# A change to a kernel

A Trainium2 kernel in Tile. Each change is traced through the code before it is run; then its result is given, and at the end why.

## The inputs

From the reference program:

~~~python
D_MODEL = 1024
BATCH = 1
SEQ = 512
DEPTH = 1
PLE_DIM = 256
MLA_HEADS = 8
MLA_NOPE_DIM = 64
MLA_ROPE_DIM = 32
MLA_V_DIM = 64
Q_LORA_RANK = 384
KV_LORA_RANK = 256
SB_HEADS = 8
SB_HEAD_DIM = 64
MLA_WIDTH = MLA_HEADS * MLA_V_DIM
SB_WIDTH = SB_HEADS * SB_HEAD_DIM
MIX_WIDTH = MLA_WIDTH + SB_WIDTH
IN_SPLITS = (Q_LORA_RANK,
             Q_LORA_RANK + KV_LORA_RANK,
             Q_LORA_RANK + KV_LORA_RANK + MLA_ROPE_DIM,
             Q_LORA_RANK + KV_LORA_RANK + MLA_ROPE_DIM + SB_WIDTH,
             Q_LORA_RANK + KV_LORA_RANK + MLA_ROPE_DIM + 2 * SB_WIDTH)
IN_COLS = Q_LORA_RANK + KV_LORA_RANK + MLA_ROPE_DIM + 3 * SB_WIDTH
ROPE_THETA = 10000.0
Q_BLOCK = 128
N_EXPERTS = 32
TOP_K = 4
D_FF = 1024
SWIGLU_LIMIT = 7.0
SWIGLU_ALPHA = 1.702
EXPERT_BLOCK = 128
RMS_EPS = 1e-6
MAX_POS_OFFSET = 4096
kernel_name = "hybrid_mla_stickbreak_moe_ple"
_drawn_inputs = setup_inputs
def setup_inputs(seed: int = 0) -> dict:
    key = jax.random.key(seed)
    ks = jax.random.split(key, 24)
    def nrm(k, shape, scale):
        return jax.random.normal(k, shape, jnp.float32) * scale
    def gain(k, shape):
        return 1.0 + 0.05 * jax.random.normal(k, shape, jnp.float32)
    offsets = jax.random.randint(ks[2], (BATCH, 1), 0, MAX_POS_OFFSET, dtype=jnp.int32)
    positions = offsets + jnp.arange(SEQ, dtype=jnp.int32)[None, :]
    return {
        'x': nrm(ks[0], (BATCH, SEQ, D_MODEL), 1.0),
        'p': nrm(ks[1], (DEPTH, BATCH, SEQ, PLE_DIM), 1.0),
        'positions': positions,
        'w_in': nrm(ks[3], (DEPTH, D_MODEL, IN_COLS), D_MODEL ** -0.5),
        'g_attn': gain(ks[4], (DEPTH, D_MODEL)),
        'g_cq': gain(ks[5], (DEPTH, Q_LORA_RANK)),
        'w_uq': nrm(ks[6], (DEPTH, Q_LORA_RANK, MLA_HEADS * (MLA_NOPE_DIM + MLA_ROPE_DIM)), Q_LORA_RANK ** -0.5),
        'g_ckv': gain(ks[7], (DEPTH, KV_LORA_RANK)),
        'w_ukv': nrm(ks[8], (DEPTH, KV_LORA_RANK, MLA_HEADS * (MLA_NOPE_DIM + MLA_V_DIM)), KV_LORA_RANK ** -0.5),
        'g_out_mla': gain(ks[9], (DEPTH, MLA_WIDTH)),
        'g_out_sb': gain(ks[10], (DEPTH, SB_WIDTH)),
        'w_o': nrm(ks[11], (DEPTH, MIX_WIDTH, D_MODEL), MIX_WIDTH ** -0.5),
        'g_moe': gain(ks[12], (DEPTH, D_MODEL)),
        'w_router': nrm(ks[13], (DEPTH, D_MODEL, N_EXPERTS), D_MODEL ** -0.5),
        'b_router': nrm(ks[14], (DEPTH, N_EXPERTS), 0.01),
        'w_gu': nrm(ks[15], (DEPTH, N_EXPERTS, D_MODEL, 2 * D_FF), D_MODEL ** -0.5),
        'b_gu': nrm(ks[16], (DEPTH, N_EXPERTS, 2 * D_FF), 0.01),
        'w_dn': nrm(ks[17], (DEPTH, N_EXPERTS, D_FF, D_MODEL), D_FF ** -0.5),
        'b_dn': nrm(ks[18], (DEPTH, N_EXPERTS, D_MODEL), 0.01),
        'g_ple': gain(ks[19], (DEPTH, D_MODEL)),
        'w_ple_gate': nrm(ks[20], (DEPTH, D_MODEL, D_MODEL), D_MODEL ** -0.5),
        'w_ple_proj': nrm(ks[21], (DEPTH, PLE_DIM, D_MODEL), PLE_DIM ** -0.5),
        'g_final': gain(ks[22], (D_MODEL,)),
    }
def setup_inputs(seed=0):
    import zlib
    import numpy as np
    out = dict(_drawn_inputs(seed))
    spreads = {}
    factors = {'b_router': 2.859, 'b_gu': 8.0, 'b_dn': 8.0, 'g_ple': 8.0}
    for name, (base, spread) in spreads.items():
        noise = np.random.default_rng([zlib.crc32(name.encode()), seed]).standard_normal(out[name].shape)
        drawn = base * np.exp(spread * noise) if base else spread * noise
        out[name] = __import__('jax').numpy.asarray(drawn.astype(out[name].dtype))
    for name, factor in factors.items():
        out[name] = (out[name] * factor).astype(out[name].dtype)
    return out
~~~

## The kernel

This version passes the check below. Parts that the changes do not touch are left out, as marked.

~~~python
import math
from contextlib import ExitStack
import concourse.bass as bass
import concourse.tile as tile
from concourse import mybir
from concourse.bass import ds
from concourse._compat import with_exitstack
F32 = mybir.dt.float32
F16 = mybir.dt.float16
BF16 = mybir.dt.bfloat16
I32 = mybir.dt.int32
U32 = mybir.dt.uint32
AF = mybir.ActivationFunctionType
OP = mybir.AluOpType
AX = mybir.AxisListType
PSUM = bass.MemoryType.PSUM
P = 128
D = 1024
SEQ = 512
NT = SEQ // P
KD = D // P
NE = 32
TOPK = 4
EPS = 1e-6
SW = 256.0
SX = 16.0
S = SW * SX
NEG = -1.0e30
CAPS = [128, 128] + [128] * 4 + [112] * 2 + [96] * 4 + [80] * 6 + [72] * 2 + [64] * 12
MAXBLK = 48
SHIFT = 1200
RUNS = [0, 1]
for _i in range(15):
    RUNS += [2 + _i, 31 - _i]
@with_exitstack
def hybrid_layer(ctx: ExitStack, tc: tile.TileContext, x, p, positions, w_in, g_attn, g_cq, w_uq, g_ckv,
                 w_ukv, g_out_mla, g_out_sb, w_o, g_moe, w_router, b_router, w_gu, b_gu, w_dn, b_dn,
                 g_ple, w_ple_gate, w_ple_proj, g_final, out):
    nc = tc.nc
    V, A, G, PE, SY = nc.vector, nc.scalar, nc.gpsimd, nc.tensor, nc.sync
    def bc(ap, n):
        return ap.to_broadcast(n)
# ... lines 43 to 46 left out
    cst = ctx.enter_context(tc.tile_pool(name="cst", bufs=1))
    rawp = ctx.enter_context(tc.tile_pool(name="rawp", bufs=2))
    hlp = ctx.enter_context(tc.tile_pool(name="hlp", bufs=2))
    small = ctx.enter_context(tc.tile_pool(name="small", bufs=2))
    s8p = ctx.enter_context(tc.tile_pool(name="s8p", bufs=2, reuse_waits="tile"))
    rm = ctx.enter_context(tc.tile_pool(name="rm", bufs=1, reuse_waits="tile"))
    att = ExitStack()
    T16 = 6
    ap_ = att.enter_context(tc.tile_pool(name="att", bufs=1, reuse_waits="tile"))
    po = att.enter_context(tc.tile_pool(name="po", bufs=2, space=PSUM, reuse_waits="tile"))
    pz = att.enter_context(tc.tile_pool(name="pz", bufs=2, space=PSUM, reuse_waits="tile"))
    pm = att.enter_context(tc.tile_pool(name="pm", bufs=2, space=PSUM, reuse_waits="tile"))
    def tmp32():
        return ap_.tile([P, 512], F32, name="t32", tag="t32", bufs=6)
    def load(name, ap, kk, n, eng=None, pool=None):
        r = (pool or rawp).tile([P, 4096], F32, name="raw", tag="raw")
        v = r[:, :kk * n].rearrange("p (k n) -> p k n", k=kk)
        if ap is not None:
            (eng or SY).dma_start(v, ap)
        return v
    def split_pieces(v, n):
        t = hlp.tile([P, 2, 4096], F16, name="whl", tag="raw")
        hv, lv = (t[:, q].rearrange("p (k n) -> p k n", k=v.shape[1]) for q in range(2))
        w = v.shape[2] // n
        for m in range(n):
            q = slice(m * w, (m + 1) * w)
            A.activation(hv[:, :, q], v[:, :, q], AF.Copy, scale=SW)
            V.scalar_tensor_tensor(lv[:, :, q], v[:, :, q], SW, hv[:, :, q], op0=OP.mult, op1=OP.subtract)
        return hv, lv
    def split(v, scales=None, pool=None):
        kk, n = v.shape[1], v.shape[2]
        t = (pool or hlp).tile([P, 2, 4096], F16, name="whl", tag="raw")
        hv, lv = (t[:, q, :kk * n].rearrange("p (k n) -> p k n", k=kk) for q in range(2))
        if scales is None:
            for k in range(0, kk, -(-kk // 2)):
                q = slice(k, min(kk, k + -(-kk // 2)))
                A.activation(hv[:, q], v[:, q], AF.Copy, scale=SW)
                V.scalar_tensor_tensor(lv[:, q], v[:, q], SW, hv[:, q], op0=OP.mult, op1=OP.subtract)
        else:
            for k in range(kk):
                A.activation(hv[:, k], v[:, k], AF.Copy, scale=scales[:, k:k + 1])
                V.scalar_tensor_tensor(lv[:, k], v[:, k], scales[:, k:k + 1], hv[:, k], op0=OP.mult,
                                       op1=OP.subtract)
        return hv, lv
    def kview(ap):
        return ap.rearrange("(k p) f -> p k f", p=P)
    acc = cst.tile([P, NT, D], F32, name="acc")
# ... lines 94 to 100 left out
    posi = ap_.tile([NT, 2 * P], I32, name="posi", tag="t16h", bufs=T16)[:, :P]
# ... lines 102 to 106 left out
    for name, g in (("attn", g_attn), ("cq", g_cq), ("ckv", g_ckv), ("om", g_out_mla), ("os", g_out_sb),
# ... lines 108 to 111 left out
        r0 += n
    G.iota(jp, pattern=[[1, P]], base=0, channel_multiplier=-1, allow_small_or_imprecise_dtypes=True)
    identf = cst.tile([P, P], F32, name="identf")
    V.tensor_scalar(identf, jp, 0.0, None, op0=OP.is_equal)
    ident = cst.tile([P, P], F16, name="ident")
    V.tensor_copy(ident, identf)
    identb = ap_.tile([P, P], BF16, name="identb")
    V.tensor_copy(identb, identf)
    cmask = ap_.tile([P, P], BF16, name="cmask")
    V.tensor_scalar(cmask, jp, 0.0, NEG, op0=OP.is_gt, op1=OP.mult)
    smask = ap_.tile([P, P], BF16, name="smask")
    V.tensor_scalar(smask, jp, 0.0, NEG, op0=OP.is_le, op1=OP.mult)
    ntri = ap_.tile([P, P], F16, name="ntri")
    V.tensor_scalar(ntri, jp, 0.0, -1.0, op0=OP.is_le, op1=OP.mult)
    nones = cst.tile([P, P], F16, name="nones")
    V.memset(nones, -1.0)
    onesm = cst.tile([P, P], F16, name="onesm")
    V.memset(onesm, 1.0)
    before = cst.tile([P, P], F16, name="before")
    V.tensor_scalar(before, jp, 0.0, None, op0=OP.is_gt)
    slots = cst.tile([P, P], F16, name="slots")
    G.iota(slots, pattern=[[1, P]], base=-SHIFT, channel_multiplier=0, allow_small_or_imprecise_dtypes=True)
    slotf = cst.tile([P, P], F32, name="slotf")
    G.iota(slotf, pattern=[[1, P]], base=0, channel_multiplier=0, allow_small_or_imprecise_dtypes=True)
    pcol = cst.tile([P, 1], F32, name="pcol")
    G.iota(pcol, pattern=[[0, 1]], base=0, channel_multiplier=1, allow_small_or_imprecise_dtypes=True)
    mhalf = cst.tile([P, 8], F32, name="mhalf")
    G.memset(mhalf, -0.5)
    freq = ap_.tile([P, 16], F32, name="freq")
# ... lines 141 to 144 left out
    def rstd_of(ss, n, mul=1.0, name="rs"):
        w = ss.shape[1]
        r = small.tile([P, w], F32, name=name, bufs=4)
        G.tensor_scalar(r, ss, 1.0 / n, EPS, op0=OP.mult, op1=OP.add)
        G.tensor_tensor(r, r, mhalf[:, :w], op=OP.pow)
        if mul != 1.0:
            G.tensor_scalar(r, r, mul, None, op0=OP.mult)
        return r
    def hl(hi, lo, src, scale):
        A.activation(hi, src, AF.Copy, scale=scale)
        V.scalar_tensor_tensor(lo, src, scale, hi, op0=OP.mult, op1=OP.subtract)
    def mm3(ps, ah, al, bh, bl, first, last):
        PE.matmul(ps, ah, bh, start=first, stop=False, skip_group_check=True)
        PE.matmul(ps, ah, bl, start=False, stop=False, skip_group_check=True)
        PE.matmul(ps, al, bh, start=False, stop=last, skip_group_check=True)
    def mmp(name="mm"):
        return pm.tile([P, 512], F32, name=name, tag="mm")
    def ptp():
        return mmp("tp")
    gps = mmp()
    PE.transpose(gps[:, :r0], rows[:r0], identf[:r0, :r0])
    gx = cst.tile([P, 48], F32, name="gx")
    V.tensor_scalar(gx[:, :r0], gps[:, :r0], SX, None, op0=OP.mult)
    gw = cst.tile([P, 48], F32, name="gw")
    V.tensor_scalar(gw[:, :r0], gps[:, :r0], SW, None, op0=OP.mult)
    def gc(name, t=None):
        a, n = gcol[name]
        return (gx if t is None else t)[:, a:a + n]
# ... lines 173 to 175 left out
    post = small.tile([P, NT], F32, name="post")
# ... lines 177 to 181 left out
    MAGIC = 12582912.0
# ... lines 183 to 187 left out
    for c in (c1, c2, c3):
        V.scalar_tensor_tensor(ang, nrd, -c, ang, op0=OP.mult, op1=OP.add)
    V.tensor_scalar(ang, ang, math.pi, -math.pi, op0=OP.min, op1=OP.max)
    sin_t = ap_.tile([P, NT, 16], F32, name="sin_t")
    A.activation(sin_t, ang, AF.Sin)
    V.scalar_tensor_tensor(ang, ang, -1.0, ang, op0=OP.mult, op1=OP.max)
    V.tensor_scalar(ang, ang, -1.0, math.pi / 2, op0=OP.mult, op1=OP.add)
    cos_t = ap_.tile([P, NT, 16], F32, name="cos_t")
    sin_i = A.activation(cos_t, ang, AF.Sin)
    junk = cst.tile([P, D], BF16, name="junk")
    epsc = cst.tile([P, 1], F32, name="epsc")
    V.memset(epsc, EPS)
    xs2 = [s8p.tile([P, 2, D], F32, name="xs", tag="s8") for _ in range(2)]
    xs = [xs2[i // 2][:, i % 2] for i in range(NT)]
    for i in range(NT):
        ss = small.tile([P, 1], F32, name="ss", bufs=4)
        A.activation(junk, acc[:, i], AF.Square, accum_out=ss)
        sq_ = A.activation(ss, ss, AF.Sqrt, scale=1.0 / D, bias=epsc)
        r = small.tile([P, 1], F32, name="rx", bufs=4)
# ... lines 207 to 209 left out
    for dep in (sq_, sin_i):
        tc.add_manual_dep(pl_.ins, dep.ins.name, mybir.DependencyInfo(mybir.DependencyClass.NoSync,
                          mybir.DependencyReason.DATA), reason="table order")
    uTh = ap_.tile([P, KD, SEQ], F16, name="uTh", tag="t8", bufs=2)
    uTl = ap_.tile([P, KD, SEQ], F16, name="uTl", tag="t8", bufs=2)
# ... lines 215 to 219 left out
    sqh = s8p.tile([P, 8, SEQ], F16, name="sqh", tag="s8")
    sql = s8p.tile([P, 8, SEQ], F16, name="sql", tag="s8")
    def sb_unit(w, off, m, scale):
        ps = mmp()
        for k in range(KD):
            mm3(ps, w[0][:, k, m * P:(m + 1) * P], w[1][:, k, m * P:(m + 1) * P], uTh[:, k], uTl[:, k],
                k == 0, k == KD - 1)
        hl(sqh[:, off + m], sql[:, off + m], ps, scale / S)
    def tok_proj(ps, ah, al, w, c0, c1):
        kk = w[0].shape[1]
        for k in range(kk):
            mm3(ps, ah[:, k], al[:, k], w[0][:, k, c0:c1], w[1][:, k, c0:c1], k == 0, k == kk - 1)
    def tk(t, i):
        return t[:, :, i * P:(i + 1) * P]
    vsh = ap_.tile([P, NT, 512], F16, name="vsh", tag="vs", bufs=2)
    vsl = ap_.tile([P, NT, 512], F16, name="vsl", tag="vs", bufs=2)
    def vs_unit(i, w):
        ps = mmp()
        tok_proj(ps, tk(uTh, i), tk(uTl, i), w, 0, 512)
        hl(vsh[:, i], vsl[:, i], ps, SX / S)
    cqh = ap_.tile([P, 3, SEQ], F16, name="cqh")
    cql = ap_.tile([P, 3, SEQ], F16, name="cql")
    ckh = ap_.tile([P, 2, SEQ], F16, name="ckh", tag="m2", bufs=2)
    ckl = ap_.tile([P, 2, SEQ], F16, name="ckl", tag="m2", bufs=2)
    kr = ap_.tile([P, NT, 32], F32, name="kr")
    def c_unit(i, w, n, nr, th, tl):
        ps = mmp()
        tok_proj(ps[:, :n + nr], tk(uTh, i), tk(uTl, i), w, 0, n + nr)
        ss = small.tile([P, 1], F32, name="ssc", bufs=4)
        cs = ap_.tile([P, 384], F32, name="cs", tag="cs", bufs=3)
        A.activation(cs[:, :n], ps[:, :n], AF.Copy, scale=1.0 / S)
        A.activation(junk[:, :n], ps[:, :n], AF.Square, scale=1.0 / S, accum_out=ss)
        r = rstd_of(ss, n)
        V.tensor_scalar(cs[:, :n], cs[:, :n], r, None, op0=OP.mult)
        if nr:
            V.tensor_scalar(kr[:, i], ps[:, n:n + nr], 1.0 / S, None, op0=OP.mult)
            rope(kr[:, i:i + 1], i, 1)
        def rest():
            tp = ptp()
            for k in range(n // P):
                PE.transpose(tp[:, k * P:(k + 1) * P], cs[:, k * P:(k + 1) * P], identf)
            hl(tk(th, i), tk(tl, i), tp[:, :n].rearrange("p (k t) -> p k t", t=P), SX)
        return rest
    def rope(x12, i, h):
        cb = cos_t[:, i:i + 1].to_broadcast([P, h, 16])
        sb = sin_t[:, i:i + 1].to_broadcast([P, h, 16])
        t = small.tile([P, 2, 8, 16], F32, name="rt")
        x1, x2 = x12[:, :, :16], x12[:, :, 16:]
        t1, t2 = t[:, 0, :h], t[:, 1, :h]
        V.tensor_tensor(t1, x2, sb, op=OP.mult)
        V.tensor_tensor(t2, x1, sb, op=OP.mult)
        V.tensor_tensor(x1, x1, cb, op=OP.mult)
        V.tensor_tensor(x2, x2, cb, op=OP.mult)
        V.tensor_tensor(x1, x1, t1, op=OP.subtract)
        V.tensor_tensor(x2, x2, t2, op=OP.add)
    wrt = ap_.tile([P, KD, NE], F32, name="wrt")
    SY.dma_start(wrt, kview(w_router[0]))
    brt = ap_.tile([P, NE], F32, name="brt")
    SY.dma_start(brt, b_router.to_broadcast([P, NE]))
    rmoe = ap_.tile([P, NT], F32, name="rmoe")
    M16 = rm.tile([P, NT, NE], F16, name="M16")
    posf = rm.tile([P, NT, NE], F32, name="posm")
    X3 = rm.tile([P, NT, 3, NE], F16, name="X3")
    btab = rm.tile([64, 2 * D], F16, name="btab")
    uhl, gmb = [], None
    erow = rm.tile([96, 3, NE], F32, name="erow")
    ecol = rm.tile([96, 1], F32, name="ecol")
    permbd = rm.tile([96, 3, NE], F16, name="permbd")
    st256 = rm.tile([64, 2], F16, name="st256")
# ... lines 289 to 301 left out
    def bias_l():
        later["bgr"] = load("bgu", None, 1, 2 * D)[:, 0]
        for q in range(2):
            SY.dma_start(later["bgr"][q * 32:(q + 1) * 32], b_gu)
    def bias_w():
        b = later["bgr"]
        for c in range(0, 2 * D, 512):
            t = ap_.tile([P, 512], F16, name="bth", tag="t16h", bufs=T16)[32:64]
            A.activation(btab[0:32, c:c + 512], b[0:32, c:c + 512], AF.Copy, scale=SX)
            A.activation(t, b[32:64, c:c + 512], AF.Copy, scale=SX)
            V.scalar_tensor_tensor(btab[32:64, c:c + 512], b[32:64, c:c + 512], SX, t, op0=OP.mult, op1=OP.subtract)
    wq = {}
    vmh = ap_.tile([P, NT, 512], F16, name="vmh")
    vml = ap_.tile([P, NT, 512], F16, name="vml")
    kT = {}
    def head_transposes(t, th, tl):
        for g in range(2):
            ps = ptp()
            for h in range(4):
                PE.transpose(ps[:96, h * P:(h + 1) * P], t[:, g * 4 + h], identf)
            hl(th[:, g * 4:(g + 1) * 4], tl[:, g * 4:(g + 1) * 4],
               ps[:96].rearrange("p (h t) -> p h t", h=4), SX)
    def kv_unit(i):
        if i == 0:
            kT[0] = ap_.tile([P, 8, SEQ], F16, name="kTh", tag="t8", bufs=2)
            kT[1] = ap_.tile([P, 8, SEQ], F16, name="kTl", tag="t8", bufs=2)
        t = ap_.tile([P, 8, 96], F32, name="kt", tag="qkt", bufs=2)
# ... lines 329 to 338 left out
    qT = [ap_.tile([P, 8, SEQ], F16, name=n_) for n_ in ("qTh", "qTl")]
    def q_unit(i):
        t = ap_.tile([P, 8, 96], F32, name="qt", tag="qkt", bufs=2)
        for hg in range(2):
            ps = mmp()
            tok_proj(ps[:, :384], tk(cqh, i), tk(cql, i), wq["q"], hg * 384, (hg + 1) * 384)
            A.activation(t[:, hg * 4:(hg + 1) * 4], ps[:, :384].rearrange("p (h c) -> p h c", h=4), AF.Copy,
                         scale=1.0 / S)
        rope(t[:, :, 64:], i, 8)
        later["q", i] = lambda: head_transposes(t, tk(qT[0][:96], i), tk(qT[1][:96], i))
    def tmp16():
        return (ap_.tile([P, 512], F16, name="t16h", tag="t16h", bufs=T16),
                ap_.tile([P, 512], F16, name="t16l", tag="t16l", bufs=T16))
    def sb_stages(i, hs, o):
# ... lines 353 to 355 left out
        def blk(t, n, j):
            c = (n * (i + 1) + j) * P
            return t[:, c:c + P]
        def scores():
            z = pz.tile([P, 512], F32, name="z", tag="z")
            first = True
            for n, h in enumerate(hs):
                pp = slice((h % 2) * 64, (h % 2) * 64 + 64)
                for j in range(i + 1):
                    k_ = slice(j * P, (j + 1) * P)
                    mm3(blk(z, n, j), sqh[pp, 4 + h // 2, k_], sql[pp, 4 + h // 2, k_], sqh[pp, h // 2, q_],
                        sql[pp, h // 2, q_], first, False)
                    first = False
                PE.matmul(blk(z, n, i), identb, smask, start=False, stop=True, skip_group_check=True)
            st["z"] = z
        def soft():
            t = tmp32()[:, :w]
            zz = st["z"][:, :w]
            A.activation(t, zz, AF.Abs)
            A.activation(t, t, AF.Exp, scale=-1.0)
            A.activation(t, t, AF.Ln, bias=1.0)
            V.scalar_tensor_tensor(t, zz, 0.0, t, op0=OP.max, op1=OP.add)
            sh, sl = tmp16()
            V.tensor_copy(sh[:, :w], t)
            V.tensor_tensor(sl[:, :w], t, sh[:, :w], op=OP.subtract)
            st["s"] = sh, sl
        def sums():
            for n in range(len(hs)):
                for j in range(i + 1):
                    for jj in range(j, i + 1):
                        for s_ in st["s"]:
                            PE.matmul(blk(st["z"], n, j), ntri if jj == j else nones, blk(s_, n, jj), start=False,
                                      stop=jj == i, skip_group_check=True)
        def probs():
            t = tmp32()[:, :w]
            A.activation(t, st["z"][:, :w], AF.Exp)
            ah, al = tmp16()
            A.activation(ah[:, :w], t, AF.Copy, scale=1024.0)
            V.scalar_tensor_tensor(al[:, :w], t, 1024.0, ah[:, :w], op0=OP.mult, op1=OP.subtract)
            st["a"] = ah, al
        def pv():
            ah, al = st["a"]
            for n, h in enumerate(hs):
                for j in range(i + 1):
                    mm3(o()[:, h], blk(ah, n, j), blk(al, n, j), vsh[:, j, h * 64:(h + 1) * 64],
                        vsl[:, j, h * 64:(h + 1) * 64], j == 0, j == i)
        return scores, soft, sums, probs, pv
    mla_scale = 96 ** -0.5
    def mla_stages(i, hs, o, rsum):
        n = (i + 1) * P
        w = len(hs) * n
        st = {}
        def scores():
            qh, ql = (tk(t_, i) for t_ in qT)
            ps = pz.tile([P, 512], F32, name="s", tag="s")
            for m, h in enumerate(hs):
                r = ps[:, m * n:(m + 1) * n]
                mm3(r, qh[:96, h], ql[:96, h], kT[0][:96, h, :n], kT[1][:96, h, :n], True, False)
                PE.matmul(r[:, n - P:], identb, cmask, start=False, stop=True, skip_group_check=True)
            st["s"] = ps
        def soft():
            ps = st["s"]
            mx = small.tile([P, 4], F32, name="mx", bufs=4)
            V.tensor_reduce(mx[:, :len(hs)], ps[:, :w].rearrange("p (m n) -> p m n", n=n), axis=AX.X, op=OP.max)
            sc = mla_scale / (SX * SX)
            V.tensor_scalar(mx[:, :len(hs)], mx[:, :len(hs)], -sc, None, op0=OP.mult)
            pt = tmp32()
            for m, h in enumerate(hs):
                A.activation(pt[:, m * n:(m + 1) * n], ps[:, m * n:(m + 1) * n], AF.Exp, scale=sc,
                             bias=mx[:, m:m + 1], accum_out=rsum()[:, h:h + 1])
            st["p"] = pt
        def transposes():
            for c in range(0, w, P):
                PE.transpose(st["s"][:, c:c + P], st["p"][:, c:c + P], identf)
        def parts():
            st["h"] = tmp16()
            hl(st["h"][0][:, :w], st["h"][1][:, :w], st["s"][:, :w], 1024.0)
        def pv():
            ph, pl = st["h"]
            for m, h in enumerate(hs):
                for j in range(i + 1):
                    c = m * n + j * P
                    mm3(o()[:, h], ph[:, c:c + P], pl[:, c:c + P], vmh[:, j, h * 64:(h + 1) * 64],
                        vml[:, j, h * 64:(h + 1) * 64], j == 0, j == i)
        return scores, soft, transposes, parts, pv
    def units(i):
        g = {3: 1, 2: 1, 1: 2, 0: 4}[i]
        if g > 1:
            return [list(range(a + b, a + b + 2 * g, 2)) for b in range(0, 8, 2 * g) for a in range(2)]
        return [[h] for h in range(8)]
    mT = {}
    dense = []
    def fill(ns):
        while dense and ns > 0:
            c, f = dense.pop(0)
            f()
            ns -= c
    acco, rs_t = {}, {}
    def acc_o(i, g):
        if (i, g) not in acco:
            acco[i, g] = po.tile([P, 8, 64], F32, name="o%d" % g, tag="o")
        return acco[i, g]
    def rsum_of(i):
        if i not in rs_t:
            rs_t[i] = small.tile([P, 8], F32, name="rsum", bufs=3)
        return rs_t[i]
    def group_out(i, g):
        ps = acco.pop((i, g))
        o = ap_.tile([P, 512], F32, name="o", tag="qkt", bufs=2)
        if g == 0:
            rsum = rs_t.pop(i)
            rr = small.tile([P, 8], F32, name="rr")
# ... lines 468 to 473 left out
        ss = small.tile([P, 1], F32, name="sso", bufs=4)
# ... lines 475 to 477 left out
        def rest():
            if i not in mT:
                mT[i] = (ap_.tile([P, KD, P], F16, name="mTh", tag="m2", bufs=2),
                         ap_.tile([P, KD, P], F16, name="mTl", tag="m2", bufs=2))
            tp = ptp()
            for k in range(4):
                PE.transpose(tp[:, k * P:(k + 1) * P], o[:, k * P:(k + 1) * P], identf)
            hl(mT[i][0][:, g * 4:(g + 1) * 4], mT[i][1][:, g * 4:(g + 1) * 4],
               tp.rearrange("p (k t) -> p k t", k=4), SX)
        return rest
    def wo_unit(i, n):
        ps = mmp()
        tok_proj(ps, *mT[i], wq["o", n], 0, 512)
        V.scalar_tensor_tensor(acc[:, i, n * 512:(n + 1) * 512], ps, 1.0 / S, acc[:, i, n * 512:(n + 1) * 512],
                               op0=OP.mult, op1=OP.add)
    def route_a(i):
        ss = small.tile([P, 1], F32, name="ssm", bufs=4)
# ... lines 495 to 498 left out
        for q in range(2):
# ... lines 500 to 507 left out
            hT.append(t)
        later["h", i] = hT
    def route_b(i):
        hT = later.pop(("h", i))
        ps = mmp()
        for k in range(KD):
            PE.matmul(ps[:, :NE], hT[k // 4][:, (k % 4) * P:(k % 4 + 1) * P], wrt[:, k], start=k == 0, stop=k == KD - 1)
        lg = small.tile([P, NE], F32, name="lg")
        V.scalar_tensor_tensor(lg, ps[:, :NE], rmoe[:, i:i + 1], brt, op0=OP.mult, op1=OP.add)
        t8 = small.tile([P, 8], F32, name="t8v")
        i8 = small.tile([P, 8], U32, name="i8v")
        V.max(t8, lg)
        V.max_index(i8, t8, lg)
        idf = small.tile([P, 4], F32, name="idf")
        V.tensor_copy(idf, i8[:, :4])
        eq = small.tile([P, 4, NE], F32, name="eq", bufs=1)
        V.tensor_tensor(eq, slotf[:, :NE].rearrange("p (o e) -> p o e", o=1).to_broadcast([P, 4, NE]),
                        idf.rearrange("p (k o) -> p k o", o=1).to_broadcast([P, 4, NE]), op=OP.is_equal)
        with nc.allow_low_precision(reason="zeros and one 1"):
            V.tensor_reduce(M16[:, i], eq.rearrange("p k e -> p e k"), axis=AX.X, op=OP.add)
        for ii in range(NT - 1, i - 1, -1):
            PE.matmul(ps[:, NE:2 * NE], before if ii == i else onesm, M16[:, ii], start=ii == NT - 1, stop=ii == i)
        V.scalar_tensor_tensor(posf[:, i], M16[:, i], -float(SHIFT), ps[:, NE:2 * NE], op0=OP.mult, op1=OP.add)
        def gates():
            nmx = small.tile([P, 1], F32, name="nmx")
            V.tensor_scalar(nmx, t8[:, 0:1], -1.0 / SX, None, op0=OP.mult)
            ex = small.tile([P, NE], F32, name="ex")
            A.activation(ex, lg, AF.Exp, scale=1.0 / SX, bias=nmx)
            V.tensor_tensor(ex, ex, M16[:, i], op=OP.mult)
            gs = small.tile([P, 1], F32, name="gs")
            V.tensor_reduce(gs, ex, axis=AX.X, op=OP.add)
            V.reciprocal(gs, gs)
            V.tensor_scalar(gs, gs, SX, None, op0=OP.mult)
            hl(X3[:, i, 0], X3[:, i, 1], ex, gs)
        return gates
    def u_parts(i, q):
        c = slice(q * 512, (q + 1) * 512)
        un = tmp32()
        V.scalar_tensor_tensor(un, acc[:, i, c], rmoe[:, i:i + 1], gmb[:, c], op0=OP.mult, op1=OP.mult)
        hl(uhl[0][:, i, c], uhl[1][:, i, c], un, SX)
    def run_units(us, ns):
        n = len(us)
        for k in range(n + 2):
            now = us[k] if k < n else []
# ... lines 552 to 561 left out
            fill(ns)
            for u in old:
                u[4]()
    def chunk_loads(reg):
        if isinstance(reg, int):
            gu, dn = w_gu[reg], w_dn[reg]
        else:
            gu = w_gu[ds(reg, 1)].rearrange("o d f -> (o d) f")
            dn = w_dn[ds(reg, 1)].rearrange("o d f -> (o d) f")
        gv, dv = kview(gu), kview(dn)
        r = []
        for q in (0, 2, 1, 3):
            r.append(lambda pool=None, q=q: load("gu", gv[:, :, q * 512:(q + 1) * 512], KD, 512, pool=pool))
        for q in range(2):
            r.append(lambda pool=None, q=q: load("dn", dv[:, q * 4:(q + 1) * 4], 4, D, pool=pool))
        return r
# ... lines 578 to 582 left out
    def load_chunk(s_, q):
        if s_ not in loaders:
            reg = s_ if s_ < 2 else SY.value_load(order[0:1, s_:s_ + 1], min_val=0, max_val=NE - 1)
            loaders[s_] = chunk_loads(reg)
        return loaders[s_][q](pool=raw2 if nld % 4 >= 2 else rawp)
    jobs = [(s_, q) for s_ in RUNS for q in range(6)] + [("t", q) for q in range(3)]
    raws, parts = {}, {}
    nld, nsp, nhl = 0, 0, 0
    RUN, AHEAD = 4, 2
    order = rm.tile([1, NE], I32, name="order")
    raw2 = None
    def issue(upto):
        nonlocal nld
        while nld < min(upto, len(jobs)):
            raws[jobs[nld]] = load_chunk(*jobs[nld])
            nld += 1
    w_qs = split_pieces(r_qs, 4)
    r_ks = load("ks", wiv[:, :, 1184:1696], KD, 512)
# ... lines 601 to 609 left out
        vs_unit(i, w_vs)
    w_cq = split(r_cq)
    r_ckv = load("ckv", wiv[:, :, 384:672], KD, 288)
    later = {}
    def c_first(i, w, n, nr, th, tl):
        later[i, n] = c_unit(i, w, n, nr, th, tl)
    def ckv_w():
        later["w"] = split(r_ckv)
        later["r_uq"] = load("uq", kview(w_uq), 3, 768)
    def uq_w():
        wq["kv"] = split(later["r_ukv"], gc("ckv", gw))
        wq["q"] = split(later["r_uq"], gc("cq", gw))
    def ukv_l():
        later["r_ukv"] = load("ukv", kview(w_ukv), 2, 1024)
    for i in range(NT):
        dense.append((3900, lambda i=i: c_first(i, w_cq, 384, 0, cqh, cql)))
        if i == 1:
            dense.append((0, ckv_w))
        if i:
            dense.append((200, lambda i=i: later[i - 1, 384]()))
    dense.append((0, ukv_l))
    for i in range(NT):
        dense.append((2900, lambda i=i: c_first(i, later["w"], 256, 32, ckh, ckl)))
        dense.append((200, (lambda i=i: later[i - 1, 256]()) if i else (lambda: later[3, 384]())))
        if i == 0:
            dense.append((0, uq_w))
    dense.append((200, lambda: later[3, 256]()))
    for i in range(NT):
        dense.append((2600, lambda i=i: kv_unit(i)))
        dense.append((400, lambda i=i: later["k", i]()))
    dense.append((2900, lambda: q_unit(3)))
    dense.append((400, lambda: later["q", 3]()))
    def sb_units(i):
        return [sb_stages(i, hs, lambda: acc_o(i, 1)) for hs in units(i)]
    def mla_units(i):
        return [mla_stages(i, hs, lambda: acc_o(i, 0), lambda: rsum_of(i)) for hs in units(i)]
    def zipped(a, b):
        n = max(len(a), len(b))
        r = []
        for k in range(n):
            r.append(a[k * len(a) // n:(k + 1) * len(a) // n] + b[k * len(b) // n:(k + 1) * len(b) // n])
        return r
    def wo_split(n):
        wq["o", n] = split(later["r_wo", n], gw[:, gcol["om"][0]:gcol["om"][0] + 8])
    run_units([[u] for u in sb_units(3)], 6200)
    fill(1e9)
    def wo_load(n):
        later["r_wo", n] = load("wo%d" % n, kview(w_o)[:, :, n * 512:(n + 1) * 512], KD, 512)
    bias_l()
    wo_load(0)
    dense.append((0, bias_w))
    dense.append((0, lambda: wo_load(1)))
    for i in (2, 1, 0):
        dense.append((2900, lambda i=i: q_unit(i)))
        dense.append((400, lambda i=i: later["q", i]()))
    dense.append((0, router_w))
    rest = [group_out(3, 1)]
    run_units(zipped(mla_units(3), sb_units(2)), 1300)
    fill(1e9)
    def route(i):
        later["g", i] = route_b(i)
    for i in (3, 2, 1, 0):
        rest.append(group_out(i, 0))
# ... lines 673 to 676 left out
        if i == 1:
            gmb = ap_.tile([P, D], F32, name="gmb", tag="vs", bufs=2)
            SY.dma_start(gmb, g_moe[0:1].to_broadcast([P, D]))
            uhl += [s8p.tile([P, NT, D], F16, name=n_, tag="s8") for n_ in ("uh", "ul")]
# ... lines 681 to 691 left out
        if i:
            dense.append((0, lambda i=i: later["g", i]()))
            rest = [group_out(i - 1, 1)]
            us = zipped(mla_units(i - 1), sb_units(i - 2) if i > 1 else [])
            run_units(us, 11000 / (len(us) + 2))
    fill(1e9)
    for q in range(2):
        u_parts(0, q)
    later["g", 0]()
    att.close()
    moe = ExitStack()
    raw2 = ctx.enter_context(tc.tile_pool(name="raw2", bufs=2, reuse_waits="tile"))
    hl2 = ctx.enter_context(tc.tile_pool(name="hl2", bufs=1, reuse_waits="tile"))
    mp = mk = moe.enter_context(tc.tile_pool(name="moe", bufs=1, reuse_waits="tile"))
    ph_ = moe.enter_context(tc.tile_pool(name="ph", bufs=4, space=PSUM, reuse_waits="tile"))
    py_ = moe.enter_context(tc.tile_pool(name="py", bufs=2, space=PSUM, reuse_waits="tile"))
    pg_ = moe.enter_context(tc.tile_pool(name="pg", bufs=2, space=PSUM, reuse_waits="tile"))
    uh, ul = uhl
    issue(RUN)
    def pg(name="pg"):
        return pg_.tile([P, 512], F32, name=name, tag="pg")
    slots2 = mk.tile([P, P], F16, name="slots2")
    G.iota(slots2.rearrange("p (a s) -> p a s", a=2), pattern=[[0, 2], [1, 64]], base=-SHIFT, channel_multiplier=0,
           allow_small_or_imprecise_dtypes=True)
    XT = mk.tile([96, NT, P], F16, name="XT")
    XS = mk.tile([P, NT, 3, NE], F16, name="XS")
    XP = mk.tile([P, NT, NE], F32, name="XP")
    perm256 = mk.tile([64, NE], F16, name="perm256")
    perm1 = mk.tile([96, NE], F16, name="perm1")
    eid = mk.tile([NE, 2], F16, name="eid")
    srt = mk.tile([P, 2, NE], F32, name="srt")
    def sort_rank():
        M3 = mk.tile([P, NT, 3, NE], F16, name="M3")
# ... lines 725 to 731 left out
        krow = mk.tile([96, NE], F32, name="krow")
        V.scalar_tensor_tensor(krow, cps[:96, :NE], 32.0, erow[:, 0], op0=OP.mult, op1=OP.add)
        kcol = mk.tile([96, 1], F32, name="kcol")
# ... lines 735 to 737 left out
        gtm = mk.tile([96, NE], F32, name="gtm")
        rank = mk.tile([96, 1], F32, name="rank")
# ... lines 740 to 746 left out
    def sort_cols():
        xps = pg_.tile([P, 1024], F16, name="xps", tag="pg")
        for i in range(NT):
            PE.transpose(xps[:96, i * P:(i + 1) * P], X3[:, i].rearrange("p a e -> p (a e)"), ident)
        V.tensor_copy(XT.rearrange("q i t -> q (i t)"), xps[:96, :SEQ])
        sps = pg()
        PE.matmul(sps[:, 0:NE], eid[:, 0:1].to_broadcast([NE, P]), perm1[:NE], start=True, stop=True)
        PE.matmul(sps[:, NE:2 * NE], eid[:, 1:2].to_broadcast([NE, P]), perm1[:NE], start=True, stop=True)
        V.tensor_copy(order, sps[0:1, :NE])
        V.tensor_copy(srt.rearrange("p a s -> p (a s)"), sps[:, :2 * NE])
    def sort_perm():
        xs_ps = pg()
        for i in range(NT):
            PE.matmul(xs_ps[:, i * 96:(i + 1) * 96], XT[:, i], permbd.rearrange("q a s -> q (a s)"), start=True,
                      stop=True)
        V.tensor_copy(XS.rearrange("p i a s -> p (i a s)"), xs_ps[:, :NT * 96])
        V.tensor_copy(XP, xs_ps[:, :NT * 96].rearrange("p (i a s) -> p i a s", i=NT, a=3)[:, :, 2])
    tot = mk.tile([1, 1], I32, name="tot")
    binfo = mk.tile([P, 3], F32, name="binfo")
    bstart = mk.tile([P, MAXBLK], F32, name="bstart")
    bint = mk.tile([1, 2, MAXBLK], I32, name="bint")
    def over_blocks():
        caps = mk.tile([P, NE], F32, name="caps")
        s0 = 0
        while s0 < NE:
            s1 = s0
            while s1 < NE and CAPS[s1] == CAPS[s0]:
                s1 += 1
            G.memset(caps[:, s0:s1], float(CAPS[s0]))
            s0 = s1
        over = mk.tile([P, NE], F32, name="over")
        nb = mk.tile([P, NE], F32, name="nb")
        tb = mk.tile([P, NE], F32, name="tb")
# ... lines 780 to 784 left out
        cb = mk.tile([P, NE], F32, name="cb")
        zr = mk.tile([P, NE], F32, name="zr")
# ... lines 787 to 789 left out
        bpos = mk.tile([P, 1], F32, name="bpos")
        V.tensor_scalar(tb, cb, pcol, None, op0=OP.is_le)
        V.tensor_reduce(bpos, tb, axis=AX.X, op=OP.add)
        boh = mk.tile([P, NE], F32, name="boh")
        V.tensor_scalar(boh, slotf[:, :NE], bpos, None, op0=OP.is_equal)
        fs = mk.tile([P, NE], F32, name="fs")
# ... lines 796 to 803 left out
    def over_rows():
        bps = pg()
        for a in range(3):
            PE.transpose(bps[:, a * P:(a + 1) * P], binfo[:, a:a + 1].to_broadcast([P, P]), identf)
        V.tensor_copy(bstart, bps[:, 2 * P:2 * P + MAXBLK])
        for a in range(2):
            V.tensor_scalar(bint[:, a], bps[0:1, a * P:a * P + MAXBLK], 31.0, None, op0=OP.min)
    bdr = [mp.tile([P, 512], F32, name="bdr", tag="yh", bufs=4)[:64] for _ in range(2)]
    for n in range(2):
        for q in range(2):
            SY.dma_start(bdr[n][q * 32:(q + 1) * 32], b_dn[:, n * 512:(n + 1) * 512])
    bdh, bdl = (mp.tile([P, D], F16, name="bd", tag="yl", bufs=4)[:64] for _ in range(2))
    def bias_parts():
        for n in range(2):
            hl(bdh[:, n * 512:(n + 1) * 512], bdl[:, n * 512:(n + 1) * 512], bdr[n], SW)
    def bias_down(tiles):
        for i in tiles:
            for n in range(2):
                ps = pg()
                for q, b_ in enumerate((bdh, bdl)):
                    PE.matmul(ps, XT[:64, i], b_[:, n * 512:(n + 1) * 512], start=q == 0, stop=q == 1)
                V.scalar_tensor_tensor(acc[:, i, n * 512:(n + 1) * 512], ps, 1.0 / S,
                                       acc[:, i, n * 512:(n + 1) * 512], op0=OP.mult, op1=OP.add)
    def onehots(pos, c, dup):
        oh = mp.tile([P, NT, P], F16, name="oh", bufs=2)
        cc = 2 * c if dup else c
        for i in range(NT):
            V.tensor_scalar(oh[:, i, :cc], slots2[:, :cc] if dup else slots[:, :c], pos(i), None, op0=OP.is_equal)
        return oh
    def gather(oh, gate, c, dup, parts=True):
        cc = 2 * c if dup else c
        if parts:
            xT = mp.tile([P, 2, KD, P], F16, name="xT", tag="xT", bufs=2)
        else:
            xT = mp.tile([P, KD, P], F32, name="xTf", tag="xT", bufs=2)
        for n in range(2 if parts else 1):
            us = (uhl[n],) if parts else uhl
            for q in range(2):
                ps = pg()
                for k in range(4):
                    for j, u_ in enumerate(us):
                        for i in range(NT):
                            PE.matmul(ps[:, k * c:(k + 1) * c], u_[:, i, (q * 4 + k) * P:(q * 4 + k + 1) * P],
                                      oh[:, i, :c], start=i == 0 and j == 0, stop=i == NT - 1 and j == len(us) - 1)
                A.activation((xT[:, n] if parts else xT)[:, q * 4:(q + 1) * 4, :c],
                             ps[:, :4 * c].rearrange("p (k c) -> p k c", k=4), AF.Copy, scale=1.0 if parts else SW)
# ... lines 850 to 852 left out
        gcl = mp.tile([P, 1], F32, name="gcl", bufs=2)
        t2 = mp.tile([P, 2], F32, name="t2", bufs=2)
        V.tensor_scalar(t2[:cc], ps[:cc, 0:2], 1.0 / (SX * SW), None, op0=OP.mult)
        V.tensor_tensor(gcl[:cc], t2[:cc, 0:1], t2[:cc, 1:2], op=OP.add)
        tp = pg_.tile([P, 1024], F16, name="ohT_ps", tag="pg")
        for i in range(NT):
            PE.transpose(tp[:cc, i * P:(i + 1) * P], oh[:, i, :cc], ident)
        ohT = mp.tile([P, SEQ], F16, name="ohT", bufs=4)
        A.activation(ohT[:cc], tp[:cc, :SEQ], AF.Copy)
        return xT, gcl, ohT
    def up_half(wg, wl_, xT, brow, j, c):
        hs = []
        for off, get in ((0, wg), (D, wl_)):
            w = get()
            ps = ph_.tile([P, 512], F32, name="hps", tag="ph")
            for m in range(4):
                o = ps[:, m * c:(m + 1) * c]
                col = off + j * 512 + m * P
                PE.matmul(o, btab[:, col:col + P], brow.to_broadcast([64, c]), start=True, stop=False)
                f = slice(m * P, (m + 1) * P)
                for k in range(KD):
# ... lines 874 to 881 left out
        glu = mp.tile([P, 512], F32, name="glu", bufs=1)
        sg = mp.tile([P, 512], F32, name="sg", bufs=1)
        ln = mp.tile([P, 512], F32, name="ln", bufs=2)
        n = 4 * c
        V.tensor_scalar(glu[:, :n], hs[0], 1.0 / S, 7.0, op0=OP.mult, op1=OP.min)
        A.activation(sg[:, :n], glu[:, :n], AF.Sigmoid, scale=1.702)
        V.tensor_scalar(ln[:, :n], hs[1], 7.0 * S, -7.0 * S, op0=OP.min, op1=OP.max)
        V.scalar_tensor_tensor(ln[:, :n], ln[:, :n], S, glu[:, :n], op0=OP.add, op1=OP.mult)
        V.tensor_tensor(ln[:, :n], ln[:, :n], sg[:, :n], op=OP.mult)
        return ln[:, :n].rearrange("p (m c) -> p m c", m=4)
    def act_split(lv, c):
        t = mp.tile([P, 4, 2, P], F16, name="acts", bufs=2)
        w = c if c <= 64 else P
        ah, al = t[:, :, 0, :c], t[:, :, 1, :c]
        if c <= 64:
            t = t.rearrange("p m a c -> p m (a c)")
            ah, al = t[:, :, :c], t[:, :, c:2 * c]
        hl(ah, al, lv, SX / S)
        return (t[:, :, :2 * c] if c <= 64 else None), ah, al
    def down(y, act, raw, w, j, c, last):
        for m in range(4):
            for n in range(2):
                first, end = j == 0 and m == 0, last and m == 3
                cols = slice(n * 512, (n + 1) * 512)
                if w is None:
                    PE.matmul(y[n][:c], act[:, m], raw[:, m, cols], start=first, stop=end, skip_group_check=True)
                    continue
                both, ah, al = act
                if both is None:
                    mm3(y[n][:c], ah[:, m], al[:, m], w[0][:, m, cols], w[1][:, m, cols], first, end)
                else:
                    PE.matmul(y[n][:2 * c], both[:, m], w[0][:, m, cols], start=first, stop=end,
                              skip_group_check=True)
                    PE.matmul(y[n][:c], ah[:, m], w[1][:, m, cols], start=False, stop=end, skip_group_check=True)
    def y_out(y, gcl, c):
        yh = mp.tile([P, D], F16, name="yh", tag="yh", bufs=4)
        yl = mp.tile([P, D], F16, name="yl", tag="yl", bufs=4)
        for n in range(2):
            s_ = slice(n * 512, (n + 1) * 512)
            A.activation(yh[:c, s_], y[n][:c], AF.Copy, scale=gcl[:c])
            V.scalar_tensor_tensor(yl[:c, s_], y[n][:c], gcl[:c], yh[:c, s_], op0=OP.mult, op1=OP.subtract)
        return yh, yl
    def combine(group):
        for i in range(NT):
            for n in range(2):
                ps = pg()
                last = len(group) - 1
                for e, (yh, yl, ohT, c) in enumerate(group):
                    for q, y_ in enumerate((yh, yl)):
                        PE.matmul(ps, ohT[:c, i * P:(i + 1) * P], y_[:c, n * 512:(n + 1) * 512],
                                  start=e == 0 and q == 0, stop=e == last and q == 1)
                V.scalar_tensor_tensor(acc[:, i, n * 512:(n + 1) * 512], ps, 1.0 / SX,
                                       acc[:, i, n * 512:(n + 1) * 512], op0=OP.mult, op1=OP.add)
    def overflow():
        nover = nc.values_load(tot[0:1, 0:1], min_val=0, max_val=MAXBLK)
        with tc.For_i(0, nover, 1) as b:
            lds = chunk_loads(SY.value_load(bint[0:1, 1, ds(b, 1)], min_val=0, max_val=NE - 1))
            rp = V.value_load(bint[0:1, 0, ds(b, 1)], min_val=0, max_val=NE - 1)
            xc = mp.tile([P, NT, 1], F32, name="xc")
            V.tensor_copy(xc, XP[:, :, ds(rp, 1)])
            st = mp.tile([P, 1], F32, name="st")
            V.tensor_copy(st, bstart[:, ds(b, 1)])
            V.tensor_scalar(xc, xc, st, None, op0=OP.subtract)
            gt = mp.tile([P, NT, 2], F16, name="gt")
            for q in range(2):
                V.tensor_copy(gt[:, :, q:q + 1], XS[:, :, q, ds(rp, 1)])
            br = mp.tile([64, 1], F16, name="br")
# ... lines 949 to 952 left out
            y = [py_.tile([P, 512], F32, name="y", tag="py") for _ in range(2)]
# ... lines 954 to 956 left out
    NATIVE = [c < 128 for c in CAPS]
    def advance(upto):
        nonlocal nsp, nhl
        while nsp <= min(upto, len(jobs) - 1):
            issue(nsp + RUN)
            j = jobs[nsp]
            if j[1] == 5 and NATIVE[j[0]]:
                parts[j] = None
            else:
                parts[j] = split(raws[j], pool=hl2 if nhl % 3 == 2 else hlp)
                nhl += 1
            nsp += 1
    def take(s_, q):
        advance(jobs.index((s_, q)) + AHEAD)
        return parts.pop((s_, q))
    def prep(s_, between=None):
        c = CAPS[s_]
        pos = posf if s_ < 2 else XP
        oh = onehots(lambda i: pos[:, i, s_:s_ + 1], c, c <= 64)
        if between is not None:
            between()
        X_ = X3 if s_ < 2 else XS
        return gather(oh, lambda i: X_[:, i, 0:2, s_], c, c <= 64)
    def at(ns_, k):
        for f in extra.pop((ns_, k), ()):
            f()
    extra = {(0, 0): [sort_rank], (0, 1): [sort_cols], (0, 2): [sort_perm, bias_parts],
             (0, 3): [over_blocks], (1, 0): [over_rows, lambda: bias_down((0, 1))], (1, 1): [lambda: bias_down((2, 3))],
             (1, 4): [overflow]}
    group = []
    nxt = prep(0, lambda: advance(0))
    at(0, 0)
    for ns_, s_ in enumerate(RUNS):
# ... lines 990 to 997 left out
        if ns_ + 1 < NE:
            nxt = prep(RUNS[ns_ + 1])
        y = [py_.tile([P, 512], F32, name="y", tag="py") for _ in range(2)]
        for j in range(2):
# ... lines 1002 to 1005 left out
        group.append(y_out(y, gcl, cc) + (ohT, cc))
        if len(group) == 2:
            combine(group)
            group = []
# ... lines 1010 to 1013 left out
    tp_ = ctx.enter_context(tc.tile_pool(name="tail", bufs=1, reuse_waits="tile"))
    pt_ = ctx.enter_context(tc.tile_pool(name="pt", bufs=4, space=PSUM, reuse_waits="tile"))
    def tps_(name="tp"):
        return pt_.tile([P, 512], F32, name=name, tag="tp")
    pin = tp_.tile([P, NT, 256], F32, name="pin")
    A.dma_start(pin, p.rearrange("(i p) d -> p i d", p=P))
    gfb = tp_.tile([P, D], F32, name="gfb")
    A.dma_start(gfb, g_final.rearrange("(o d) -> o d", o=1).to_broadcast([P, D]))
    pTh = tp_.tile([P, 2, SEQ], F16, name="pTh")
    pTl = tp_.tile([P, 2, SEQ], F16, name="pTl")
# ... lines 1024 to 1029 left out
    pp_ = tp_.tile([P, NT, D], F32, name="pp")
# ... lines 1031 to 1036 left out
    hs_ = tp_.tile([P, NT, D], F32, name="hs")
    for i in range(NT):
        ss = small.tile([P, 1], F32, name="ss", bufs=4)
# ... lines 1040 to 1042 left out
    gTh = s8p.tile([P, KD, SEQ], F16, name="gTh", tag="s8")
    gTl = s8p.tile([P, KD, SEQ], F16, name="gTl", tag="s8")
# ... lines 1045 to 1050 left out
    for i in range(NT):
        for n in range(2):
            ps = tps_()
            tok_proj(ps, tk(gTh, i), tk(gTl, i), w_g[n], 0, 512)
            sg = tp_.tile([P, 512], F32, name="sgt", bufs=2)
# ... lines 1056 to 1058 left out
        ss = small.tile([P, 1], F32, name="ssf", bufs=4)
# ... lines 1060 to 1063 left out
_INS = ['x', 'p', 'positions', 'w_in', 'g_attn', 'g_cq', 'w_uq', 'g_ckv', 'w_ukv', 'g_out_mla', 'g_out_sb', 'w_o',
        'g_moe', 'w_router', 'b_router', 'w_gu', 'b_gu', 'w_dn', 'b_dn', 'g_ple', 'w_ple_gate', 'w_ple_proj',
        'g_final']
_OUTS = [((1, 512, 1024), 'float32')]
def kernel(**inputs):
# ... lines 1069 to 1075 left out
    for name in _INS:
        a = _np.ascontiguousarray(inputs[name])
        arrays[f"in_{name}_dram"] = a
        args.append(nc.dram_tensor(f"in_{name}_dram", a.shape, _mybir.dt.from_np(a.dtype), kind="ExternalInput").ap())
    for i, (shape, dtype) in enumerate(_OUTS):
        dt = _mybir.dt.from_np(_np.dtype(dtype))
        args.append(nc.dram_tensor(f"out_{i}_dram", shape, dt, kind="ExternalOutput").ap())
    with _tile.TileContext(nc) as tc:
        hybrid_layer(tc, *args)
    r = _run(nc, [arrays], core_ids=[0])
    got = tuple(r.results[0][f"out_{i}_dram"] for i in range(len(_OUTS)))
    return got[0]
~~~

## The check

Each version is built for the chip and then run in the instruction-level simulator with its race detector on. The run must end, and the outputs must be finite and agree with the reference within bounds. A version can fail by a data race, a semaphore race, a deadlock, NaN or inf, wrong values, a read of memory that it has not written, or a refusal by the build. The simulator fills memory that was never written with NaN and refuses most reads of bytes that still belong to an earlier tile. Tile gives a tile its slot at its first write; tiles of one tag take their slots in the order in which the code first writes them, while other ready work may be reordered; a deadlock over slots is found when the kernel is built. The race detector takes semaphore waits and drains, with what follows from them, as order. Queue order serves between TensorE's matmuls and transposes, except in the row-tile case below; on another engine it does not order a compute instruction's write after an earlier compute instruction's read, whatever the distance. It also counts as data races, when nothing orders them, two engines on one PSUM bank and 32-partition quadrant, reads included; two matmuls from different row tiles of one tiling mode into one bank and quadrant; and two Pool instructions in which different Q7 cores both read or both write the same 16 partitions, the cores being counted from each operand's start partition. A wait on an engine's compute instruction covers its earlier compute instructions. Most reads of SBUF or PSUM bytes last written under another tensor's name are refused, padding included.

## Change 1, to the kernel above

~~~diff
--- before.py
+++ after.py
@@ -29,9 +29,9 @@
 CAPS = [128, 128] + [128] * 4 + [112] * 2 + [96] * 4 + [80] * 6 + [72] * 2 + [64] * 12
 MAXBLK = 48
 SHIFT = 1200
-RUNS = [0, 1]
-for _i in range(15):
-    RUNS += [2 + _i, 31 - _i]
+RUNS = []
+for _i in range(16):
+    RUNS += [_i, 31 - _i]
 @with_exitstack
 def hybrid_layer(ctx: ExitStack, tc: tile.TileContext, x, p, positions, w_in, g_attn, g_cq, w_uq, g_ckv,
                  w_ukv, g_out_mla, g_out_sb, w_o, g_moe, w_router, b_router, w_gu, b_gu, w_dn, b_dn,
@@ -562,6 +562,7 @@
             fill(ns)
             for u in old:
                 u[4]()
+    later = {}
     def chunk_loads(reg):
         if isinstance(reg, int):
             gu, dn = w_gu[reg], w_dn[reg]
@@ -593,7 +594,7 @@
     raw2 = None
     def issue(upto):
         nonlocal nld
-        while nld < min(upto, len(jobs)):
+        while nld < min(upto, len(jobs)) and (jobs[nld][0] in (0, 1) or "order" in later):
             raws[jobs[nld]] = load_chunk(*jobs[nld])
             nld += 1
     w_qs = split_pieces(r_qs, 4)
@@ -610,7 +611,6 @@
         vs_unit(i, w_vs)
     w_cq = split(r_cq)
     r_ckv = load("ckv", wiv[:, :, 384:672], KD, 288)
-    later = {}
     def c_first(i, w, n, nr, th, tl):
         later[i, n] = c_unit(i, w, n, nr, th, tl)
     def ckv_w():
@@ -753,6 +753,7 @@
         PE.matmul(sps[:, 0:NE], eid[:, 0:1].to_broadcast([NE, P]), perm1[:NE], start=True, stop=True)
         PE.matmul(sps[:, NE:2 * NE], eid[:, 1:2].to_broadcast([NE, P]), perm1[:NE], start=True, stop=True)
         V.tensor_copy(order, sps[0:1, :NE])
+        later["order"] = True
         V.tensor_copy(srt.rearrange("p a s -> p (a s)"), sps[:, :2 * NE])
     def sort_perm():
         xs_ps = pg()
@@ -982,7 +983,7 @@
             f()
     extra = {(0, 0): [sort_rank], (0, 1): [sort_cols], (0, 2): [sort_perm, bias_parts],
              (0, 3): [over_blocks], (1, 0): [over_rows, lambda: bias_down((0, 1))], (1, 1): [lambda: bias_down((2, 3))],
-             (1, 4): [overflow]}
+             (5, 4): [overflow]}
     group = []
     nxt = prep(0, lambda: advance(0))
     at(0, 0)
~~~

### Trace

1. The diff, hunk by hunk.
 - `RUNS` changes from 0, 1, 2, 31, 3, 30... to 0, 31, 1, 30, 2, 29, ... 15, 16. This moves job indices, the `nld % 4` and `nhl % 3` pool choices, and the pairs given to `combine`.
 - `later = {}` moves ahead of `chunk_loads`, and the old line goes.
 - `issue` stops at a job outside experts 0 and 1 until `"order" in later`.
 - `sort_cols` sets `later["order"]` after tracing the write of `order`.
 - `overflow` moves from (1, 4) to (5, 4).

2. Is `RUNS` still a permutation? `_i` runs 0..15 and gives `_i` and `31 - _i`, so all 32 appear once. Sorted slots 0 and 1 keep their `s_ < 2` paths, since every test uses `s_`, not `ns_`. `len(jobs)` stays 195. Closed.

3. Does the move of `later` lose an entry? The first printed stores are in `c_first` and calls of `bias_l`, after both positions. Closures bind the one name in the enclosing function, and no second assignment remains. Closed.

4. Can `advance` meet a job that `issue` refused? Jobs 0..5 are expert 0; job 6 is (31, 0). `issue(RUN)` gives nld = 4. `take(0, 0)` is `advance(2)`, whose last `issue(6)` gives nld = 6. Taking chunk 3 is `advance(5)`; `issue(9)` may stop at 6, and jobs 0..5 exist. Chunk 4 is `advance(6)` and reads `raws[(31, 0)]`, so "order" must be set by then. Chunk 4 belongs to the down phase, after `nxt = prep(RUNS[ns_ + 1])`; `sort_cols` hangs at (0, 1), the first hook inside run 0. The `at` calls are in left-out lines, but the numbering puts it in the up phase. Once set, `value_load` of `order[0:1, 31:32]` follows the traced write `V.tensor_copy(order, ...)`, so Tile makes a wait.

5. Can that wait on the SP queue close a cycle? The write of `order`, at (0, 1), needs TensorE behind at most expert 0's first up half, which needs chunks 0 and 1. All six loads were issued by `take(0, 0)`, ahead of the register load. No cycle.

6. `prep(31)` now runs in run 0 and reads `XP` and `XS`; before, the first such read was in run 1. Their writer is `sort_perm`, at (0, 2). Is it traced before `prep`? Lines 990 to 997 hold the up phase and stand directly before `prep`. Two up halves with hooks 1 and 2 fit there, with 3 in the down phase. The `at` call is not printed, so this stays the open risk; if later, the read would meet unwritten bytes. `perm1`, `permbd` and `eid` come from `sort_rank`, called at (0, 0) ahead of the loop.

7. Native chunks: `CAPS[31] = 64`, so job 11 keeps its raw until `down`. 11 % 4 = 3 puts it in `raw2`; job 15 wants that slot and waits for the down matmuls. Those need only jobs 10 and 11, already loaded. Jobs 23 and 35 fall alike. Split chunks q, q+1, q+2 take three successive `nhl` values, one for each of two `hlp` slots and one `hl2` slot. Closed.

8. `overflow` at (5, 4): which slots are held across the loop? Its `y` needs both `py` slots, so hook 4 cannot lie between the first down matmul and `y_out` in the passing code. A point ahead of the downs would have jobs 12 and 13 holding both `rawp` slots. The point after `y_out` fits. There run 1 formerly had nsp = 14, nld = 17, raws 14, 15, 16 pending. Now `advance(37)` gives nsp = 38, nld = 41, raws 38, 39, 40: the same residues mod 4, one `rawp` slot free. Job 35 has been read by then, so 39's load does not wait past the loop. Pending parts 36 and 37 have `nhl` 33 and 34, residues 0 and 1, as 12 and 13 had. The pool state matches, although the load lines in `overflow` are left out.

9. Other tiles over the loop: `nxt` holds one `xT` and one `gcl` of two each and one `ohT` of four, as before. Run 5 is odd, so `combine` has emptied `group`. `tot`, `bint`, `bstart`, `XP`, `XS` have their own tags and stay live. `over_rows` at (1, 0) still precedes. `acc` additions only change order.

10. Pair (0, 31): `onehots` fills 128 columns from `slots2`, `cc` = 128, and `down` writes `y[n][:128]` with start on its first matmul, then `[:64]` without. `combine` uses each entry's own `cc`. Bias and `bdr` hooks in runs 0 and 1 do not move. Closed.

11. No printed line gives a failure. The riskiest new access is `prep(31)` reading `XP` in run 0; the hook order (0, 2) before `prep` closes it only by numbering. The second is the moved loop, closed by the 24-job shift that preserves the pool residues. The forecast is a pass, with the unseen hook position as the doubt.

Verdict before the run: it passes the check (chance of passing: 75 in 100).

### Result

The version passed the check.

## Why change 1 passed

A near version read memory that it had not written, or went out of bounds:

~~~text
RuntimeError: Attempt to read data for sbuf tensor order_291 (id: 68) accessed memory that's uninitialized
~~~

From that version to this one:

~~~diff
--- before.py
+++ after.py
@@ -563,4 +563,5 @@
             for u in old:
                 u[4]()
+    later = {}
     def chunk_loads(reg):
         if isinstance(reg, int):
@@ -594,5 +595,5 @@
     def issue(upto):
         nonlocal nld
-        while nld < min(upto, len(jobs)):
+        while nld < min(upto, len(jobs)) and (jobs[nld][0] in (0, 1) or "order" in later):
             raws[jobs[nld]] = load_chunk(*jobs[nld])
             nld += 1
@@ -611,5 +612,4 @@
     w_cq = split(r_cq)
     r_ckv = load("ckv", wiv[:, :, 384:672], KD, 288)
-    later = {}
     def c_first(i, w, n, nr, th, tl):
         later[i, n] = c_unit(i, w, n, nr, th, tl)
@@ -754,4 +754,5 @@
         PE.matmul(sps[:, NE:2 * NE], eid[:, 1:2].to_broadcast([NE, P]), perm1[:NE], start=True, stop=True)
         V.tensor_copy(order, sps[0:1, :NE])
+        later["order"] = True
         V.tensor_copy(srt.rearrange("p a s -> p (a s)"), sps[:, :2 * NE])
     def sort_perm():
~~~

The fragile place is `SY.value_load(order[0:1, s_:s_ + 1], ...)` in `load_chunk`, traced from the prefetch in `issue`. Expert 31 now comes second, so its first load is job 6. Ungated, `advance(3)`, the take of expert 0's second chunk, calls `issue(7)` and traces that read. In the old order the first sorted expert was job 12, first reached by `issue(13)` in run 1.

The near version's message, a read of `order_291` "that's uninitialized", fits this: a `value_load` of `order` was traced ahead of `V.tensor_copy(order, sps[0:1, :NE])` in `sort_cols`. The message names the tensor but not the instruction, so the particular load is likely, not shown.

Here `(jobs[nld][0] in (0, 1) or "order" in later)` stops `nld` at 6, and `later["order"] = True` stands after the copy in trace order. Every sorted load is therefore traced after the write, and Tile makes the wait. Jobs 0 to 5 cover all of expert 0; job 6 is first split by `advance(6)`, the take of chunk 4; the first `issue` after the gate opens loads it, `issue(10)` at the latest.

The rule comes from the code and the message: Tile derives a dependency from writes already traced, so a read traced ahead of the only write gets none.

On a chip. No chip run of this version is shown, and a pass in the simulator leaves that open.

The trace in hindsight. Step 4 decided it: the load count stops at 6 and every `value_load` follows the traced copy. It did not say where an ungated prefetch would read `order`: at `issue(7)`. Steps 4, 6 and 8 rested on inferred hook positions, since the `at` calls are left out; step 8 also could not see the loads in `overflow`. The pass settles for the simulator that `order` is written before the first sorted load and `XP` before `prep(31)`, and that the moved loop builds. The exact hook positions remain unprinted.

To carry over. When a job order feeding a prefetch is changed, compute the first job whose load address comes from computed data, and check that the prefetch distance cannot trace that read before the write that produces it.
